# A change to a kernel

A Trainium2 kernel in raw Bass. Each change is traced through the code before it is run; then its result is given, and at the end why.

## The inputs

From the reference program:

~~~python
D_MODEL = 2048
BATCH = 1
SEQ = 256
DEPTH = 1
DEC_BATCH = 8
DEC_SEQ = 1
PAST_LEN = 2048
PAGE_SIZE = 128
N_MEM = 256
CHUNK = 128
GMLP_GROUPS = 6
GMLP_GROUP_DIM = 128
GMLP_WIDTH = GMLP_GROUPS * GMLP_GROUP_DIM
POOL_WINDOWS = (2, 4, 8, 16)
POOL_GROUPS = len(POOL_WINDOWS)
POOL_GROUP_DIM = 192
POOL_WIDTH = POOL_GROUPS * POOL_GROUP_DIM
POOL_STATE = max(POOL_WINDOWS) - 1
XA_HEADS = 4
XA_HEAD_DIM = 128
XA_WIDTH = XA_HEADS * XA_HEAD_DIM
N_BRANCHES = 3
IN_WIDTH = 2 * GMLP_WIDTH + POOL_WIDTH + XA_WIDTH + N_BRANCHES * D_MODEL
SPLITS = (GMLP_WIDTH, 2 * GMLP_WIDTH, 2 * GMLP_WIDTH + POOL_WIDTH,
          2 * GMLP_WIDTH + POOL_WIDTH + XA_WIDTH)
N_EXPERT_GROUPS = 4
EXPERTS_PER_GROUP = 8
N_EXPERTS = N_EXPERT_GROUPS * EXPERTS_PER_GROUP
TOP_K = 2
D_EXPERT = 512
EPS = 1e-6
kernel_name = "hybrid_gmlp_pool_memxattn_hmoe_step"
_drawn_inputs = setup_inputs
def setup_inputs(seed: int = 0) -> dict:
    key = jax.random.key(seed)
    ks = iter(jax.random.split(key, 48))
    f32 = jnp.float32
    def nrm(shape, scale):
        return jax.random.normal(next(ks), shape, f32) * scale
    def gain(shape):
        return 1.0 + 0.05 * jax.random.normal(next(ks), shape, f32)
    G, E = N_EXPERT_GROUPS, EXPERTS_PER_GROUP
    return {
        "x_prompt": nrm((BATCH, SEQ, D_MODEL), 1.0),
        "x_sample": nrm((DEC_BATCH, DEC_SEQ, D_MODEL), 1.0),
        "mem_prompt": nrm((BATCH, N_MEM, D_MODEL), 1.0),
        "cache_mem_k": nrm((DEPTH, DEC_BATCH, N_MEM, XA_HEADS, XA_HEAD_DIM), 1.0),
        "cache_mem_v": nrm((DEPTH, DEC_BATCH, N_MEM, XA_HEADS, XA_HEAD_DIM), 1.0),
        "state_pool": nrm((DEPTH, DEC_BATCH, POOL_STATE, POOL_WIDTH), 1.0),
        "g_mix": gain((DEPTH, D_MODEL)),
        "w_in": nrm((DEPTH, D_MODEL, IN_WIDTH), D_MODEL ** -0.5),
        "ln_v_g": gain((DEPTH, GMLP_WIDTH)),
        "ln_v_b": nrm((DEPTH, GMLP_WIDTH), 0.02),
        "w_s": nrm((DEPTH, GMLP_GROUPS, CHUNK, CHUNK), CHUNK ** -0.5),
        "b_s": gain((DEPTH, GMLP_GROUPS, CHUNK)),
        "w_pool": nrm((DEPTH, POOL_GROUPS, POOL_GROUP_DIM, POOL_GROUP_DIM), POOL_GROUP_DIM ** -0.5),
        "pool_scale": gain((DEPTH, POOL_WIDTH)),
        "g_mem": gain((DEPTH, D_MODEL)),
        "w_mkv": nrm((DEPTH, D_MODEL, 2 * XA_WIDTH), D_MODEL ** -0.5),
        "w_br_a": nrm((DEPTH, GMLP_WIDTH, D_MODEL), GMLP_WIDTH ** -0.5),
        "w_br_b": nrm((DEPTH, POOL_WIDTH, D_MODEL), POOL_WIDTH ** -0.5),
        "w_br_c": nrm((DEPTH, XA_WIDTH, D_MODEL), XA_WIDTH ** -0.5),
        "w_o": nrm((DEPTH, D_MODEL, D_MODEL), D_MODEL ** -0.5),
        "g_ffn": gain((DEPTH, D_MODEL)),
        "w_rg": nrm((DEPTH, D_MODEL, G), D_MODEL ** -0.5),
        "b_rg": nrm((DEPTH, G), 0.01),
        "w_re": nrm((DEPTH, G, D_MODEL, E), D_MODEL ** -0.5),
        "b_re": nrm((DEPTH, G, E), 0.01),
        "w_gate": nrm((DEPTH, G, E, D_MODEL, D_EXPERT), D_MODEL ** -0.5),
        "w_up": nrm((DEPTH, G, E, D_MODEL, D_EXPERT), D_MODEL ** -0.5),
        "w_down": nrm((DEPTH, G, E, D_EXPERT, D_MODEL), D_EXPERT ** -0.5),
        "g_final": gain((D_MODEL,)),
    }
def setup_inputs(seed=0):
    import zlib
    import numpy as np
    out = dict(_drawn_inputs(seed))
    spreads = {}
    factors = {'ln_v_b': 2.935, 'b_re': 8.39}
    for name, (base, spread) in spreads.items():
        noise = np.random.default_rng([zlib.crc32(name.encode()), seed]).standard_normal(out[name].shape)
        drawn = base * np.exp(spread * noise) if base else spread * noise
        out[name] = __import__('jax').numpy.asarray(drawn.astype(out[name].dtype))
    for name, factor in factors.items():
        out[name] = (out[name] * factor).astype(out[name].dtype)
    return out
~~~

## The kernel

This version passes the check below. Parts that the changes do not touch are left out, as marked.

~~~python
import concourse.bass as bass
from concourse import mybir
from contextlib import ExitStack
F32 = mybir.dt.float32
F32R = mybir.dt.float32r
I32 = mybir.dt.int32
ALU = mybir.AluOpType
ACT = mybir.ActivationFunctionType
AX = mybir.AxisListType
P = 128
D = 2048
KT = D // P
TP, TS = 256, 8
T = TP + TS
TILES = ((0, P), (P, P), (TP, TS))
# ... lines 16 to 23 left out
NG, NE = 4, 8
NX = NG * NE
DE = 512
EPS = 1e-6
SCALE = float(DH) ** -0.5
CAP = 32
EPR = 4
ROUNDS = NX // EPR
CHUNK = 4096
CC = CHUNK // KT
FAR = 10000.0
N_MKV, N_Z, N_GRP = 4, 22, 8
N_OUT = N_Z + 8 * N_GRP
# ... lines 37 to 40 left out
Z_COLS = (768, 1024, 1280, 2304, 2560, 1536, 1792, 2048, 0, 256, 512)
GATE_COL = 2816
# ... lines 43 to 50 stand in the diff
def _span(count):
# ... lines 52 to 73 left out
A_O = _span(KT)
A_LT = _span(1)
# ... lines 76 to 83 stand in the diff
     w_re, b_re, expert_chunks, g_final) = io
    (y_prompt, y_sample, new_k, new_v, new_st_p, new_st_s, new_gv) = outs
    ctx = ExitStack()
    with ctx:
        def sb(name, n, dt=F32):
            return ctx.enter_context(nc.sbuf_tensor(name, [P, n], dt))
        def sem(name):
            return ctx.enter_context(nc.semaphore(name))
        arena = -(-nc.sbuf_base // 32) * 32
        ring = sb("ring", 4 * CHUNK + P)
        x_all = sb("x_all", 3 * D)
        trunk = sb("trunk", 3 * KT * T)
        side = sb("side", 17456)
        ident = sb("ident", P)
        small = sb("small", 272)
        npass_i = sb("npass_i", 1, I32)
        bank = [ctx.enter_context(nc.psum_tensor(f"bank{i}", [P, 512], F32)) for i in range(8)]
        def view(t, at, *dims):
            n = 1
            for d in dims:
                n *= d
            v = t[:, at:at + n]
            if len(dims) == 1:
                return v
            names = "abc"[:len(dims)]
            pat = f"p ({' '.join(names)}) -> p {' '.join(names)}"
            return v.rearrange(pat, **dict(zip(names, dims)))
# ... lines 111 to 121 left out
        at = 0
# ... lines 123 to 125 left out
        diff = view(side, 3 * BW, GG, T)
# ... lines 127 to 135 stand in the diff
        Pp = [[view(side, at + b * 512 + t * NM, NM) for t in range(2)] for b in range(2)]
# ... lines 137 to 168 left out
        UNIT0 = CHUNK + KT * T
# ... lines 170 to 175 left out
        three = [mg_hi_f, mg_lo_f, split_part("xn_hi", TRUNK0, KT * T),
                 split_part("br_hi", SIDE0 + 4096, KT * T), split_part("br_lo", SIDE0 + 4096 + KT * T, KT * T),
# ... lines 178 to 215 stand in the diff
        at += 36
        r8 = [view(side, at + 24 * i, 3, NE) for i in range(6)]
        at += 144
        r1 = [view(side, at + 3 * i, 3) for i in range(12)]
# ... lines 220 to 227 stand in the diff
        at += 9
        thr2 = view(side, at, 9)
# ... lines 230 to 251 stand in the diff
        gffnr = view(small, 228, KT)
        ssm, ssx, ssh = view(small, 60, 2), view(small, 62, 3), view(small, 65, 3)
        ssk = view(small, 136, 3, KT)
        eps_col, ssf, ss_most = view(small, 244, 1), view(small, 245, 3), view(small, 248, 3)
        ssh4 = view(small, 259, 3, 4)
        rm, rx, rh = view(small, 68, 2), view(small, 70, 3), view(small, 73, 3)
# ... lines 258 to 262 left out
        rc = view(small, 136, 4, 16)
# ... lines 264 to 270 stand in the diff
        cache_in = [sem("cache0_in"), sem("cache1_in")]
        kv_out, gv_out, st_out, y_out = sem("kv_out"), sem("gv_out"), sem("st_out"), sem("y_out")
        z_ready, z_done = sem("z_ready"), sem("z_done")
        aux_ready, aux_done = sem("aux_ready"), sem("aux_done")
        br_ready, merged = sem("br_ready"), sem("merged")
# ... lines 276 to 285 left out
        sq_blk, h_var, h_sqrt, lgt_ready, rows_last = (
            sem("sq_blk"), sem("h_var"), sem("h_sqrt"), sem("lgt_ready"), sem("rows_last"))
        sv_ready, sv_done, lg_ready = sem("sv_ready"), sem("sv_done"), sem("lg_ready")
# ... lines 289 to 302 stand in the diff
            if n < N_Z:
# ... lines 304 to 307 left out
        def lo_after(n, g=0):
            if n < POOL_LO:
                return lo_done, PIECES * (n + 1)
# ... lines 311 to 317 stand in the diff
        wmkv_v = w_mkv[0].rearrange("(p j) c -> p j c", j=KT)
# ... lines 319 to 322 left out
        chunk_v = expert_chunks.rearrange("r c p n -> p c r n")
        MKV_SLOT = (1, 0, 3, 2)
        def slot(s):
            return e_slot[s].rearrange("p (j c) -> p j c", j=KT)
        raw = [view(ring, b * KT * P, KT, P) for b in range(2)]
        def early_load(sp, n):
            c0 = Z_COLS[n // 2] + n % 2 * P
# ... lines 330 to 340 left out
        def _(sp):
# ... lines 342 to 358 left out
            with sp.Fori(0, N_GRP - 1) as g:
                for u in range(2, 10):
                    sp.wait_ge(*lo_after(N_Z + u - 2, g))
                    if u == 6:
                        sp.sem_inc(sp_step, 1)
                    if u in (6, 7):
# ... lines 365 to 374 stand in the diff
                elif n < N_OUT:
                    b = n - (N_OUT - 2)
                    branch_load(sp, slice(D - CC + b * P, D - CC + (b + 1) * P), b)
# ... lines 378 to 395 stand in the diff
                with sp.Fori(2, ROUNDS + 1) as r:
                    for c in range(ESLOTS, CPR + ESLOTS):
                        sp.wait_ge(e_used, k * (ROUNDS * CPR) + r * CPR + (c + 1 - 2 * CPR))
# ... lines 399 to 409 left out
            for i in range(4):
                t, cols = i // 2, slice(i % 2 * 1024, (i % 2 + 1) * 1024)
# ... lines 412 to 421 stand in the diff
            nc.gpsimd.memset(ident[:, :], 0.0).then_inc(pool_chain, 1)
            pool.wait_ge(pool_chain, 1)
# ... lines 424 to 429 stand in the diff
            pool.dma_start(wsN, w_s[0].rearrange("g i j -> i g j")).then_inc(const_in, 16)
            pool.dma_start(bs, b_s[0].rearrange("(o g) i -> o g i", o=1).to_broadcast([P, GG, P])).then_inc(const_in, 16)
# ... lines 432 to 497 left out
            pool.dma_start(lgb[:, NG:36], row(b_re[0].rearrange("g e -> (g e)"), P)).then_inc(router_in, 16)
            pool.wait_ge(sv_done, 1)
            nc.gpsimd.tensor_copy(br_hi, brT).then_inc(br_split, 1)
# ... lines 501 to 513 stand in the diff
                           allow_small_or_imprecise_dtypes=True).then_inc(tri_ok, 1)
            nc.gpsimd.iota(thr, pattern=[[CAP, 9]], base=0, channel_multiplier=0,
                           allow_small_or_imprecise_dtypes=True).then_inc(tri_ok, 1)
            nc.gpsimd.memset(ones, 1.0).then_inc(pool_chain, 1)
# ... lines 518 to 531 stand in the diff
# ... lines 532 to 534 left out
            def link(ins):
                chain[0] += 1
                ins.then_inc(act_chain, 1)
                act.wait_ge(act_chain, chain[0])
# ... lines 539 to 574 left out
            for n in range(Z_P, Z_U):
# ... lines 576 to 579 left out
                nc.scalar.activation(pT[:, n - Z_P, PAD:PAD + T], take_z(n)[:, 0:T], ACT.Copy).then_inc(z_done, 1)
            def row_squares(k):
# ... lines 582 to 588 stand in the diff
# ... lines 589 to 591 left out
                for t in range(2):
                    ins = nc.scalar.activation(Pp[hd % 2][t],
                                               ps[:, t * NM:(t + 1) * NM], ACT.Exp, bias=negm[:, t:t + 1],
                                               scale=SCALE, accum_out=rs[:, t:t + 1])
# ... lines 596 to 604 left out
            nc.scalar.activation(Ps[0:32, :], bank[2 + A_SS % AUX][0:32, 0:256], ACT.Exp, bias=snegm[0:32],
                                 scale=SCALE, accum_out=srs[0:32]).then_inc(exp_done, 1)
# ... lines 607 to 623 left out
            for k in range(KT):
                if k + 2 < KT:
                    split_hi(k % 2, raw_count(N_OUT + k + 2), (z_ready, Z_O + k + 1))
# ... lines 627 to 648 stand in the diff
                with act.Fori(0, ROUNDS) as r:
                    it = k * ROUNDS + r
                    act.wait_ge(e_used, it * CPR + (CREDIT + 8))
# ... lines 652 to 680 stand in the diff
            def link(ins):
                chain[0] += 1
                ins.then_inc(dve_chain, 1)
                dve.wait_ge(dve_chain, chain[0])
# ... lines 685 to 897 left out
            with dve.Fori(0, N_GRP) as g:
                for u in range(2, 8):
                    split_lo(N_Z + u, g)
                for b in range(2):
# ... lines 902 to 919 left out
                    V.tensor_tensor(mg_lo_f[:, bass.ds(g * (2 * T) + b * T, T)], gp[:, 0, :],
                                    mg_hi_f[:, bass.ds(g * (2 * T) + b * T, T)], ALU.subtract).then_inc(merged, 1)
            def take_rows(k):
# ... lines 923 to 934 stand in the diff
                    take_rows(k)
            dve.wait_ge(lg_ready, KT)
            V.tensor_copy(lgT[0:36, :], bank[7][0:36, 0:T]).then_inc(lgt_ready, 1)
# ... lines 938 to 1000 left out
            V.tensor_reduce(npf[:, 1:2], thr2, AX.X, ALU.add).then_inc(aux_done, 1)
            dve.wait_ge(aux_done, A_POS + 1)
# ... lines 1003 to 1010 stand in the diff
            link(V.tensor_scalar(den, dm, 1.0, None, ALU.add))
# ... lines 1012 to 1017 left out
            for p1, t0, t1 in ((P, 0, 2), (TS, 2, 3)):
                n = t1 - t0
                hot = ohg[0:p1, t0:t1].unsqueeze(3).to_broadcast([p1, n, NG, NE])
                V.tensor_tensor(comb[0:p1, t0:t1], hot, esel[0:p1, t0:t1].unsqueeze(2).to_broadcast([p1, n, NG, NE]),
# ... lines 1022 to 1027 stand in the diff
            npass = dve.value_load(npass_i[0:1, 0:1], min_val=1, max_val=9)
            with dve.Fori(0, npass) as k:
# ... lines 1030 to 1046 stand in the diff
                    slot_weights(bass.ds(r * EPR + EPR, EPR))
                    dve.wait_ge(silu_done, it + 1)
                    dve.wait_ge(e_used, it * CPR + (CREDIT + 16))
# ... lines 1050 to 1058 stand in the diff
                dve.wait_ge(p_step, k * (ROUNDS + 1) + (ROUNDS + 2))
# ... lines 1060 to 1079 stand in the diff
            scale_last(0).then_inc(y_final, 1)
# ... lines 1081 to 1086 left out
        def _(pe):
            mm, tr = nc.tensor.matmul, nc.tensor.transpose
# ... lines 1089 to 1130 left out
            def stay_busy(n, b=1):
                for _ in range(n):
                    mm(bank[b][:, 0:P], ident[:, :], ident[:, :], start=True, stop=True)
# ... lines 1134 to 1284 left out
            with pe.Fori(0, N_GRP) as g:
# ... lines 1286 to 1289 left out
                for b in range(2):
# ... lines 1291 to 1294 left out
                    ins.then_inc(br_ready, 1)
            pe.wait_ge(merged, 2 * N_GRP)
# ... lines 1297 to 1304 stand in the diff
                mm(bank[7][0:36, 0:T], wr[:, k, :], hgT[:, k % 2, :], start=k == 0, stop=k == KT - 1).then_inc(lg_ready, 1)
            def beside(k):
                def rows(j):
# ... lines 1308 to 1324 left out
            for t, (t0, cnt) in enumerate(TILES):
                ins = tr(ps[0:cnt, t * 36:(t + 1) * 36], lgT[0:36, t0:t0 + cnt], ident[0:36, 0:36])
# ... lines 1327 to 1335 stand in the diff
            mm(ps[:, 0:4 * NX], tri, sel4, start=True, stop=False)
            for u in range(3):
# ... lines 1338 to 1350 stand in the diff
            gather(0, 0, 0)
# ... lines 1352 to 1357 stand in the diff
                    def eaux(q):
                        pe.wait_ge(aux_done, it * JPR + (A_E + q - 1))
# ... lines 1360 to 1384 stand in the diff
                                ins = tr(ps[:, t0:t0 + cnt], Pwf[0:cnt, t, :], ident[0:cnt, 0:cnt])
# ... lines 1386 to 1404 stand in the diff
                            for j in range(4):
                                ins = tr(ps[:, j * P:(j + 1) * P], h[:, j, :], ident[:, :])
                            ins.then_inc(aux_ready, 1)
                            pe.wait_ge(aux_done, it * JPR + (A_E + JOB_H + 1))
                        pe.wait_ge(full[s], it * expert_full(CPR - ESLOTS + c % ESLOTS) + (before[s] + expert_full(c)))
# ... lines 1410 to 1415 stand in the diff
                                if c < 16:
                                    j = 2 * (c % 8) + jj
                                    ins = mm(bank[c // 8][sl, :], xgT[:, j, sl], w[:, jj, e, :], start=j == 0, stop=j == KT - 1)
                                else:
                                    n, j = (c - 16) // 2, 2 * (c % 2) + jj
                                    ins = mm(bank[2 + n][sl, :], hT[:, j, sl], w[:, jj, e, :],
# ... lines 1422 to 1428 stand in the diff
        "w_rg", "b_rg", "w_re", "b_re", "expert_chunks", "g_final"]
# ... lines 1430 to 1450 left out
    arrays, ins, outs = {}, [], []
# ... lines 1452 to 1462 left out
~~~

## The check

Each version is built for the chip and then run in the instruction-level simulator with its race detector on. The run must end, and the outputs must be finite and agree with the reference within bounds. A version can fail by a data race, a semaphore race, a deadlock, NaN or inf, wrong values, a read of memory that it has not written, or a refusal by the build. The simulator fills memory that was never written with NaN and refuses most reads of bytes that still belong to an earlier tile.

## Change 1, to the kernel above

~~~diff
--- before.py
+++ after.py
@@ -43,8 +43,9 @@
 Z_V, Z_Q, Z_P, Z_U, Z_G = 8, 14, 18, 24, 30
 Z_O = Z_G + 6 * N_GRP
 Z_END = Z_O + 16
-ESLOTS = 6
-EORDER = (4, 5, 1, 0, 3, 2)
+ESLOTS = 8
+EORDER = (4, 5, 7, 6, 1, 0, 3, 2)
+EARLY = 5
 CPR = 24
 CREDIT = ESLOTS
 _n = 0
@@ -76,8 +77,13 @@
 A_POS = _span(1)
 A_E = _n
 AUX = 5
-JPR = 18
-JOB_G, JOB_PW, JOB_H, JOB_S, JOB_LATE, JOB_NEXT = (0, 1, 2, 3), 7, 8, (9, 13, 16), 4, 12
+JPR = 22
+JOB_LATE, JOB_PW, JOB_H, JOB_NEXT, JOB_S = 8, 11, 12, 13, (14, 17, 20)
+S0, G0 = 32, 64
+ACC = ((0, P, 0, P), (0, P, P, P), (S0, S0 + TS, TP - S0, S0 + TS))
+HRING = 4
+ROWS_AT = (0, P, 3 * P)
+GF_BANK = (0, 1, 5, 0)
 def branch_kernel(nc, io, outs):
     (x_prompt, x_sample, x_cols, mem_prompt, cache_k, cache_v, state_pool, g_mix, w_in, ln_v_g, ln_v_b,
      w_s, b_s, w_pool, pool_scale, g_mem, w_mkv, w_br_a, w_br_b, w_br_c, w_o, g_ffn, w_rg, b_rg,
@@ -127,9 +133,10 @@
         sg = side[:, 0:2 * 3 * T].rearrange(
             "p (b i t) -> p b i t", b=2, i=3)
         gp = view(side, 2 * 3 * T, 4, T)
-        hgT = view(side, 2 * 3 * T + 6 * T, 2, T)
-        lgT = view(side, 2 * 3 * T + 8 * T, T)
-        hcol = view(trunk, 0, KT, T)
+        hcol = view(side, 0, HRING, T)
+        hgT = view(side, 4 * T, 2, T)
+        lgT = view(side, 6 * T, T)
+        sq_rows = view(side, 7 * T, 3, P)
         at = 4096
         kvK = view(side, at, 2, 512)
         kvV = view(side, at + 1024, 2, 512)
@@ -178,38 +185,31 @@
                  split_part("xn_lo", CHUNK, KT * T)]
         mg_hi, mg_lo, xn_hi, br_hi, br_lo, xn_lo = [v.rearrange("p (j t) -> p j t", j=KT) for v in three]
         e_slot = {0: view(ring, 0, CHUNK), 1: view(ring, CHUNK, CHUNK), 2: view(ring, UNIT0 + CHUNK, CHUNK),
-                  3: view(ring, UNIT0, CHUNK), 4: view(side, 4096, CHUNK), 5: view(side, 8192, CHUNK)}
+                  3: view(ring, UNIT0, CHUNK), 4: view(side, 4096, CHUNK), 5: view(side, 8192, CHUNK),
+                  6: view(trunk, 0, CHUNK), 7: view(side, 12544, CHUNK)}
         y = view(side, 0, 4, 512)
         hs = view(side, 2048, 512)
         h = view(side, 2560, 4, P)
         hT = view(side, 3072, 4, P)
         PwT = view(side, 3584, T)
-        at = 12288
-        gfin = view(side, at, D)
-        at += D
-        P01 = side[:, at:at + 384].rearrange("p (t e c) -> p t e c", t=3, e=EPR)
-        P01f = view(side, at, 3, P)
-        at += 384
-        Pw = side[:, at:at + 384].rearrange("p (t e c) -> p t e c", t=3, e=EPR)
-        Pwf = view(side, at, 3, P)
-        at += 384
-        Pr = side[:, at:at + 384].rearrange("p (t e c) -> p t e c", t=3, e=EPR)
-        Prf = view(side, at, 3, P)
-        at += 384
+        at = 7 * T
+        beats = view(side, at, 192).rearrange("p (t i j) -> p t i j", t=3, i=NE)
+        at += 192
+        duel = view(side, at, 192).rearrange("p (t i j) -> p t i j", t=3, i=NE)
+        at += 192
+        far = view(side, at, 3, NX)
+        at += 3 * NX
+        before_me = view(side, at, NE, NE)
+        at += NE * NE
         tri = view(side, at, P)
         ones = view(side, at + P, P)
         at += 2 * P
         lg = view(side, at, 3, 36)
         at += 108
-        combx = view(side, at, 3, NX + EPR)
-        comb = combx[:, :, 0:NX].rearrange("p t (g e) -> p t g e", g=NG)
-        at += 108
         sel = side[:, at:at + 96].rearrange("p (t g e) -> p t g e", t=3, g=NG)
         self_ = view(side, at, 3, NX)
         sel4 = view(side, at, 4 * NX)
         at += 4 * NX
-        pos = view(side, at, 3, NX + EPR)
-        at += 108
         t32 = side[:, at:at + 96].rearrange("p (t g e) -> p t g e", t=3, g=NG)
         at += 96
         r4 = [view(side, at + 12 * i, 3, NG) for i in range(3)]
@@ -220,8 +220,6 @@
         at += 36
         cut1, cut2 = view(side, at, NE), view(side, at + NE, NE)
         at += 2 * NE
-        cidx = view(side, at, CAP)
-        at += CAP
         rev = view(side, at, NE)
         at += NE
         thr = view(side, at, 9)
@@ -230,22 +228,33 @@
         at += 9
         npf = view(side, at, 2)
         at += 2
-        assert at <= 4096 + 3 * KT * T
-        at = 4096 + 3 * KT * T
+        assert at <= 3584, at
+        at = 12288
+        combx = view(side, at, 3, NX + EPR)
+        comb = combx[:, :, 0:NX].rearrange("p t (g e) -> p t g e", g=NG)
+        at += 108
+        pos = view(side, at, 3, NX + EPR)
+        at += 108
+        cidx = view(side, at, CAP)
+        at += CAP
+        assert at <= 4096 + 2 * KT * T
+        at = 12544 + CHUNK
         wr = view(side, at, KT, 36)
-        at += 576
-        lgb = view(side, at, 36)
-        at += 36
+        lgb = view(side, at + 576, 36)
+        Pw = side[:, at:at + 384].rearrange("p (t e c) -> p t e c", t=3, e=EPR)
+        Pwf = view(side, at, 3, P)
+        at += 384
+        Pr = side[:, at:at + 384].rearrange("p (t e c) -> p t e c", t=3, e=EPR)
+        Prf = view(side, at, 3, P)
+        at += 384
         assert at <= 17456, at
-        beats = view(side, 0, 192).rearrange("p (t i j) -> p t i j", t=3, i=NE)
-        duel = view(side, 192, 192).rearrange("p (t i j) -> p t i j", t=3, i=NE)
-        far = view(side, 384, 3, NX)
-        before_me = view(side, 480, NE, NE)
-        acc = view(trunk, 0, 3, D)
+        acc2 = view(trunk, CHUNK, 2, D)
+        gfin = view(trunk, CHUNK + 2 * D, D)
+        xgT = view(trunk, CHUNK + 3 * D, KT, P)
+        P01 = trunk[:, CHUNK + 3 * D + KT * P:].rearrange("p (t e c) -> p t e c", t=3, e=EPR)
         hrow = x_all.rearrange("p (t j c) -> p t j c", t=3, j=KT)
-        xgT = view(trunk, 3 * D, KT, P)
-        sq_out = view(trunk, 3 * D + KT * P, 512)
-        sq_rows = view(side, 2 * 3 * T + 4 * T, 3, P)
+        def acc(t, c0, c1):
+            return acc2[:, t, c0:c1] if t < 2 else x[S0:S0 + TS, 2, c0:c1]
         gmixc, gmemc = view(small, 0, KT), view(small, 16, KT)
         pscale = view(small, 48, GG)
         w00 = view(small, 54, GG)
@@ -264,7 +273,7 @@
         wsum = view(small, 200, TS)
         tmp16 = view(small, 208, 16)
         smx, snegm, srs = view(small, 224, 1), view(small, 225, 1), view(small, 226, 1)
-        full = [sem(f"slot{i}_full") for i in range(6)]
+        full = [sem(f"slot{i}_full") for i in range(8)]
         mem_in, x_in = [sem("mem0_in"), sem("mem1_in")], sem("x_in")
         gcol_in, const_in, ln_in, pool_in = sem("gcol_in"), sem("const_in"), sem("ln_in"), sem("pool_w_in")
         state_in, router_in, gfin_in = sem("state_in"), sem("router_in"), sem("gfin_in")
@@ -289,14 +298,14 @@
         raw_full = [sem("raw0_full"), sem("raw1_full")]
         hi_done, lo_done, lo_pool, br_split, x_step = (
             sem("hi_done"), sem("lo_done"), sem("lo_pool"), sem("br_split"), sem("x_step"))
-        sp_step, gffnr_in, xcol_in = sem("sp_step"), sem("gffnr_in"), sem("xcol_in")
+        sp_step, gffnr_in, xcol_in = sem("sp_step"), sem("gffnr_in"), [sem("xcol0_in"), sem("xcol1_in")]
         lg_exp_in, lg_exp = sem("lg_exp_in"), sem("lg_exp")
         hg_ready, acc_ready, p_hot, x_zero = sem("hg_ready"), sem("acc_ready"), sem("p_hot"), sem("x_zero")
         tri_ok, sel_ready, np_ready = sem("tri_ok"), sem("sel_ready"), sem("np_ready")
         e_used, p_ready, p_step, silu_done, h_ready, y_ready = (
             sem("e_used"), sem("p_ready"), sem("p_step"), sem("silu_done"), sem("h_ready"), sem("y_ready"))
         sq_done, f_var, f_sqrt, f_rms = sem("sq_done"), sem("f_var"), sem("f_sqrt"), sem("f_rms")
-        half_full = sem("half_full")
+        half_full, gf_ready, gf_done = sem("half_full"), sem("gf_ready"), sem("gf_done")
         y_final, ya_final, fin_ready, fin_sq, y_zero = (
             sem("y_final"), sem("ya_final"), sem("fin_ready"), sem("fin_sq"), sem("y_zero"))
         def raw_count(n, g=0):
@@ -311,7 +320,7 @@
             if n < N_Z:
                 return lo_pool, PIECES * (n + 1 - POOL_LO)
             return lo_done, g * (8 * PIECES) + PIECES * (n + 1 - N_Z + POOL_LO)
-        before = {0: 16, 1: 16, 2: 16, 3: 16, 4: 0, 5: 0}
+        before = {0: 16, 1: 16, 2: 16, 3: 16, 4: 0, 5: 0, 6: 0, 7: 0}
         def expert_full(c):
             return sum(16 for k in range(c % ESLOTS, c + 1, ESLOTS))
         win_v = w_in[0].rearrange("(p j) c -> p j c", j=KT)
@@ -365,10 +374,17 @@
                         branch_load(sp, bass.ds(g * CC + (u - 6) * P, P), u - 6)
                     else:
                         gate_load(sp, g + u // 8, u % 8)
+            def residual(k):
+                sp.dma_start(hcol[:, k % HRING:k % HRING + 2, :], x_cols[:, k:k + 2, :]).then_inc(xcol_in[k // 2 % 2], 16)
+            def expert_load(c, round_of):
+                s = EORDER[c % ESLOTS]
+                if c < CPR - 1:
+                    sp.dma_start(e_slot[s].rearrange("p (o n) -> p o n", o=1), chunk_v[:, c, round_of, :]).then_inc(full[s], 16)
+                else:
+                    for part, signal in ((slice(0, CHUNK // 2), full[s]), (slice(CHUNK // 2, CHUNK), half_full)):
+                        sp.dma_start(e_slot[s][:, part].rearrange("p (o n) -> p o n", o=1),
+                                     chunk_v[:, c, round_of, part]).then_inc(signal, 16)
             for n in range(N_OUT - 6, N_OUT + 16):
-                if n == N_OUT + 1:
-                    sp.wait_ge(z_ready, Z_O)
-                    sp.dma_start(hcol, x_cols).then_inc(xcol_in, 16)
                 sp.wait_ge(*lo_after(n - 2))
                 if n < N_OUT - 2:
                     gate_load(sp, N_GRP - 1, n - (N_OUT - 8))
@@ -378,18 +394,22 @@
                 else:
                     k = n - N_OUT
                     sp.dma_start(raw[k % 2], wo_v[:, :, k * P:(k + 1) * P]).then_inc(raw_full[k % 2], 16)
-            def expert_load(c, round_of):
-                s = EORDER[c % ESLOTS]
-                if c < CPR - 1:
-                    sp.dma_start(e_slot[s].rearrange("p (o n) -> p o n", o=1), chunk_v[:, c, round_of, :]).then_inc(full[s], 16)
-                else:
-                    for part, signal in ((slice(0, CHUNK // 2), full[s]), (slice(CHUNK // 2, CHUNK), half_full)):
-                        sp.dma_start(e_slot[s][:, part].rearrange("p (o n) -> p o n", o=1),
-                                     chunk_v[:, c, round_of, part]).then_inc(signal, 16)
-            for c, (signal, count) in enumerate(((br_ready, 2 * N_GRP), (br_ready, 2 * N_GRP), (br_ready, 2 * N_GRP),
-                                                 lo_after(N_OUT + 15), (z_ready, Z_END - 1), (z_ready, Z_END))):
+                    if k == 2:
+                        sp.wait_ge(merged, 2 + 2 * N_GRP)
+                        residual(0)
+                        residual(2)
+                    if k >= 6 and k % 2 == 0:
+                        sp.wait_ge(aux_ready, A_O + k - 4)
+                        sp.wait_ge(hg_ready, k - 4)
+                        residual(k - 2)
+                    if 3 <= k < 3 + 2 * EARLY and k % 2:
+                        expert_load(k // 2 - 1, slice(0, 1))
+            sp.wait_ge(aux_ready, A_O + KT - 4)
+            sp.wait_ge(hg_ready, KT - 4)
+            residual(KT - 2)
+            for c, (signal, count) in enumerate((lo_after(N_OUT + 15), (z_ready, Z_END - 1), (z_ready, Z_END))):
                 sp.wait_ge(signal, count)
-                expert_load(c, slice(0, 1))
+                expert_load(EARLY + c, slice(0, 1))
             sp.wait_ge(np_ready, 1)
             npass = sp.value_load(npass_i[0:1, 0:1], min_val=1, max_val=9)
             with sp.Fori(0, npass) as k:
@@ -412,10 +432,10 @@
                 sp.wait_ge(y_final, i + 1)
                 if i == 3:
                     sp.wait_ge(ya_final, 1)
-                sp.dma_start(y_prompt[0, t * P:(t + 1) * P, cols], acc[:, t, cols]).then_inc(y_out, 16)
+                sp.dma_start(y_prompt[0, t * P:(t + 1) * P, cols], acc2[:, t, cols]).then_inc(y_out, 16)
             sp.wait_ge(y_final, 5)
             sp.wait_ge(ya_final, 2)
-            sp.dma_start(y_sample[:, 0, :], acc[0:TS, 2, :]).then_inc(y_out, 16)
+            sp.dma_start(y_sample[:, 0, :], acc(2, 0, D)).then_inc(y_out, 16)
             sp.wait_ge(y_out, 80)
         @block.gpsimd
         def _(pool):
@@ -424,6 +444,8 @@
             nc.gpsimd.affine_select(out=ident[:, :], in_=ident[:, :], compare_op=ALU.not_equal, fill=1.0, base=0,
                                     pattern=[[-1, P]], channel_multiplier=1).then_inc(id_ok, 1)
             nc.gpsimd.memset(x[:, 2, :], 0.0).then_inc(x_zero, 1)
+            pool.wait_ge(x_zero, 1)
+            pool.dma_start(x[G0:G0 + 1, 2, :], g_final.rearrange("(o n) -> o n", o=1)).then_inc(gfin_in, 16)
             for t in range(2):
                 pool.wait_ge(mem_in[t], 16)
             row = lambda a, n: a.rearrange("(o n) -> o n", o=1).to_broadcast([n, a.shape[0]])
@@ -501,13 +523,13 @@
             pool.wait_ge(br_split, 1)
             nc.gpsimd.tensor_tensor(br_lo, brT, br_hi, ALU.subtract).then_inc(br_split, 1)
             pool.wait_ge(br_ready, 2 * N_GRP)
+            pool.wait_ge(merged, 2 + 2 * N_GRP)
             nc.gpsimd.memset(comb, 0.0).then_inc(tri_ok, 1)
             nc.gpsimd.memset(sel4, 0.0).then_inc(tri_ok, 1)
             nc.gpsimd.iota(cut2, pattern=[[1, NE]], base=2 - (NE - 1), channel_multiplier=0,
                            allow_small_or_imprecise_dtypes=True).then_inc(tri_ok, 1)
             nc.gpsimd.iota(cut1, pattern=[[1, NE]], base=1 - (NE - 1), channel_multiplier=0,
                            allow_small_or_imprecise_dtypes=True).then_inc(tri_ok, 1)
-            pool.dma_start(gfin, row(g_final, P)).then_inc(gfin_in, 16)
             nc.gpsimd.iota(cidx, pattern=[[1, CAP]], base=0, channel_multiplier=0,
                            allow_small_or_imprecise_dtypes=True).then_inc(tri_ok, 1)
             nc.gpsimd.iota(rev, pattern=[[-1, NE]], base=NE, channel_multiplier=0,
@@ -518,14 +540,10 @@
             pool.wait_ge(pool_chain, 3)
             nc.gpsimd.affine_select(out=tri, in_=ones, compare_op=ALU.is_gt, fill=0.0, base=0,
                                     pattern=[[1, P]], channel_multiplier=-1).then_inc(tri_ok, 1)
-            pool.wait_ge(merged, 2 + 2 * N_GRP)
+            nc.gpsimd.memset(PwT, 0.0).then_inc(y_ready, 1)
             nc.gpsimd.affine_select(out=before_me, in_=ones[:, 0:NE * NE].rearrange("p (i j) -> p i j", i=NE),
                                     compare_op=ALU.is_gt, fill=0.0, base=0, pattern=[[1, NE], [-1, NE]],
                                     channel_multiplier=0).then_inc(tri_ok, 1)
-            pool.wait_ge(aux_ready, A_LT + 1)
-            nc.gpsimd.memset(PwT, 0.0).then_inc(y_zero, 1)
-            pool.wait_ge(y_zero, 1)
-            nc.gpsimd.memset(y[:, 3, :], 0.0).then_inc(y_ready, 1)
         @block.scalar
         def _(act):
             with nc.allow_non_contiguous_dma(reason="per-channel gains, 64 bytes a partition"):
@@ -582,7 +600,8 @@
                 act.wait_ge(aux_ready, A_O + k + 1)
                 ps = bank[2 + (A_O + k) % AUX]
                 for t, (_, n) in enumerate(TILES):
-                    nc.scalar.activation(sq_rows[0:n, t, :], ps[0:n, t * P:(t + 1) * P], ACT.Square, scale=D ** -0.5,
+                    c0 = ROWS_AT[t]
+                    nc.scalar.activation(sq_rows[0:n, t, :], ps[0:n, c0:c0 + P], ACT.Square, scale=D ** -0.5,
                                          accum_out=ssk[0:n, t, k:k + 1]).then_inc(sq_blk, 1)
             def exp_head(hd):
                 act.wait_ge(negm_ready, hd + 1 + (hd > 1))
@@ -627,22 +646,25 @@
                 act.wait_ge(z_done, Z_O + k + 1)
                 if k >= 2:
                     act.wait_ge(lg_ready, k - 1)
-                nc.scalar.activation(hgT[:, k % 2, :], hcol[:, k, :], ACT.Copy, scale=gffnr[:, k:k + 1]).then_inc(hg_ready, 1)
+                nc.scalar.activation(hgT[:, k % 2, :], hcol[:, k % HRING, :], ACT.Copy, scale=gffnr[:, k:k + 1]).then_inc(hg_ready, 1)
                 row_squares(k)
             act.wait_ge(h_var, 1)
             nc.scalar.activation(rh, ssh, ACT.Sqrt, bias=eps_col).then_inc(h_sqrt, 1)
             ps = bank[2 + (A_O + KT - 1) % AUX]
-            nc.scalar.activation(x[0:TS, 2, D - P:D], ps[0:TS, 2 * P:3 * P], ACT.Copy)
+            nc.scalar.activation(x[0:TS, 2, D - P:D], ps[0:TS, 3 * P:4 * P], ACT.Copy)
+            nc.scalar.activation(x[S0:S0 + TS, 2, D - P:D], ps[S0:S0 + TS, 2 * P:3 * P], ACT.Copy)
             nc.scalar.activation(x[:, 0:2, D - P:D], ps[:, 0:2 * P].rearrange("p (t c) -> p t c", t=2),
                                  ACT.Copy).then_inc(rows_last, 1)
             act.wait_ge(lg_exp_in, 1)
             nc.scalar.activation(r4[0], r4[0], ACT.Exp).then_inc(lg_exp, 1)
+            act.wait_ge(z_ready, Z_END)
+            for n in range(4):
+                act.wait_ge(gf_ready, n + 1)
+                nc.scalar.activation(gfin[:, n * 512:(n + 1) * 512], bank[GF_BANK[n]][:, :], ACT.Copy).then_inc(gf_done, 1)
             act.wait_ge(lg_exp_in, 2)
             nc.scalar.activation(r1[5], r1[5], ACT.Exp).then_inc(lg_exp, 1)
-            act.wait_ge(z_ready, Z_END)
-            act.wait_ge(aux_ready, A_LT + 1)
-            for t in range(3):
-                nc.scalar.activation(acc[:, t, :], x[:, t, :], ACT.Copy).then_inc(acc_ready, 1)
+            for t in range(2):
+                nc.scalar.activation(acc2[:, t, :], x[:, t, :], ACT.Copy).then_inc(acc_ready, 1)
             act.wait_ge(np_ready, 1)
             npass = act.value_load(npass_i[0:1, 0:1], min_val=1, max_val=9)
             with act.Fori(0, npass) as k:
@@ -652,29 +674,31 @@
                     nc.scalar.activation(hs, bank[0][:, :], ACT.Silu).then_inc(silu_done, 1)
                     for n in range(4):
                         act.wait_ge(e_used, it * CPR + (CREDIT + 18 + 2 * n))
+                        if n == 3:
+                            act.wait_ge(sq_done, it * 9 + 10)
                         nc.scalar.activation(y[:, n, :], bank[2 + n][:, :], ACT.Copy).then_inc(y_ready, 1)
                         if n == 0:
                             nc.scalar.activation(ssf[:, 2:3], eps_col, ACT.Sqrt)
-                        for t, (_, cnt) in enumerate(TILES):
+                        for t, (p0, p1, _, _) in enumerate(ACC):
                             if n == 3:
                                 break
                             q = 3 * n + t
                             act.wait_ge(aux_done, it * JPR + (A_E + JOB_S[n] + t + 1))
                             act.wait_ge(sq_done, it * 9 + (q + 1))
-                            nc.scalar.activation(sq_out[0:cnt, :], acc[0:cnt, t, n * 512:(n + 1) * 512], ACT.Square,
-                                                 scale=D ** -0.5, accum_out=ssh4[0:cnt, t, n:n + 1]).then_inc(sq_done, 1)
+                            nc.scalar.activation(y[p0:p1, 3, :], acc(t, n * 512, (n + 1) * 512), ACT.Square,
+                                                 scale=D ** -0.5, accum_out=ssh4[p0:p1, t, n:n + 1]).then_inc(sq_done, 1)
             act.wait_ge(f_var, 1)
-            for t, (_, cnt) in enumerate(TILES):
+            for t, (p0, p1, _, _) in enumerate(ACC):
                 act.wait_ge(fin_ready, t + 1)
-                nc.scalar.activation(sq_out[0:cnt, :], bank[2 + t][0:cnt, :], ACT.Square, scale=D ** -0.5,
-                                     accum_out=ssf[0:cnt, t:t + 1]).then_inc(fin_sq, 1)
+                nc.scalar.activation(y[p0:p1, t, :], bank[2 + t][p0:p1, :], ACT.Square, scale=D ** -0.5,
+                                     accum_out=ssf[p0:p1, t:t + 1]).then_inc(fin_sq, 1)
                 act.wait_ge(fin_sq, t + 1)
-                nc.scalar.activation(rx[0:cnt, t:t + 1], ssf[0:cnt, t:t + 1], ACT.Sqrt,
-                                     bias=ss_most[0:cnt, t:t + 1]).then_inc(f_sqrt, 1)
+                nc.scalar.activation(rx[p0:p1, t:t + 1], ssf[p0:p1, t:t + 1], ACT.Sqrt,
+                                     bias=ss_most[p0:p1, t:t + 1]).then_inc(f_sqrt, 1)
             act.wait_ge(f_rms, 2)
-            nc.scalar.activation(acc[:, 1, 1024:1536], acc[:, 1, 1024:1536], ACT.Copy, scale=rx[:, 1:2]).then_inc(ya_final, 1)
+            nc.scalar.activation(acc2[:, 1, 1024:1536], acc2[:, 1, 1024:1536], ACT.Copy, scale=rx[:, 1:2]).then_inc(ya_final, 1)
             act.wait_ge(f_rms, 3)
-            nc.scalar.activation(acc[0:TS, 2, 0:1536], acc[0:TS, 2, 0:1536], ACT.Copy, scale=rx[0:TS, 2:3]).then_inc(ya_final, 1)
+            nc.scalar.activation(acc(2, 0, 1536), acc(2, 0, 1536), ACT.Copy, scale=rx[S0:S0 + TS, 2:3]).then_inc(ya_final, 1)
         @block.vector
         def _(dve):
             chain = [0]
@@ -923,12 +947,13 @@
                 ps = take(A_O + k)
                 dve.wait_ge(sq_blk, 3 * (k + 1))
                 cols = slice(k * P, (k + 1) * P)
-                V.tensor_copy(x[0:TS, 2, cols], ps[0:TS, 2 * P:3 * P])
+                V.tensor_copy(x[0:TS, 2, cols], ps[0:TS, 3 * P:4 * P])
+                V.tensor_copy(x[S0:S0 + TS, 2, cols], ps[S0:S0 + TS, 2 * P:3 * P])
                 V.tensor_copy(x[:, 0:2, cols], ps[:, 0:2 * P].rearrange("p (t c) -> p t c", t=2)).then_inc(aux_done, 1)
-            dve.wait_ge(xcol_in, 16)
             for k in range(KT):
+                dve.wait_ge(xcol_in[k // 2 % 2], 16 * (k // 4 + 1))
                 dve.wait_ge(z_ready, Z_O + k + 1)
-                V.tensor_tensor(hcol[:, k, :], hcol[:, k, :], bank[k % 2][:, 0:T], ALU.add).then_inc(z_done, 1)
+                V.tensor_tensor(hcol[:, k % HRING, :], hcol[:, k % HRING, :], bank[k % 2][:, 0:T], ALU.add).then_inc(z_done, 1)
                 if k + 2 < KT:
                     split_lo(N_OUT + k + 2)
                 if k < KT - 1:
@@ -1003,8 +1028,8 @@
             V.tensor_copy(npass_i[:, :], npf[:, 1:2]).then_inc(np_ready, 1)
             def take_gather(q, base, job):
                 dve.wait_ge(aux_ready, base + (A_E + job + 1))
-                V.tensor_tensor(xgT[:, 4 * q:4 * q + 4, :], bank[7 - job % 2][:, :].rearrange("p (j t) -> p j t", j=4),
-                                gffnr[:, 4 * q:4 * q + 4].unsqueeze(2).to_broadcast([P, 4, P]), ALU.mult).then_inc(aux_done, 1)
+                V.tensor_tensor(xgT[:, 2 * q:2 * q + 2, :], bank[7 - job % 2][:, 0:2 * P].rearrange("p (j t) -> p j t", j=2),
+                                gffnr[:, 2 * q:2 * q + 2].unsqueeze(2).to_broadcast([P, 2, P]), ALU.mult).then_inc(aux_done, 1)
             take_gather(0, 0, 0)
             dve.wait_ge(lg_exp, 2)
             link(V.tensor_reduce(gsum, r4[0], AX.X, ALU.add))
@@ -1022,6 +1047,7 @@
                                 ALU.mult).then_inc(sel_ready, 1)
             dve.wait_ge(sel_ready, 4)
             slot_weights(slice(0, EPR))
+            V.memset(y[:, 3, :], 0.0).then_inc(y_zero, 1)
             link(V.tensor_scalar(pos[:, :, NX:NX + EPR], pos[:, :, 0:EPR], -float(CAP), None, ALU.add))
             link(V.tensor_copy(combx[:, :, NX:NX + EPR], combx[:, :, 0:EPR]))
             dve.wait_ge(np_ready, 1)
@@ -1030,17 +1056,16 @@
                 with dve.Fori(0, ROUNDS) as r:
                     it = k * ROUNDS + r
                     def add(n, job):
-                        for t, (_, cnt) in enumerate(TILES):
+                        for t, (p0, p1, _, _) in enumerate(ACC):
                             dve.wait_ge(aux_ready, it * JPR + (A_E + job + t + 1))
-                            xv = acc[0:cnt, t, n * 512:(n + 1) * 512]
-                            V.tensor_tensor(xv, xv, bank[7 - (job + t) % 2][0:cnt, :], ALU.add).then_inc(aux_done, 1)
-                    take_gather(1, it * JPR, JOB_G[1])
-                    take_gather(2, it * JPR, JOB_G[2])
-                    take_gather(3, it * JPR, JOB_G[3])
-                    dve.wait_ge(acc_ready, 3)
-                    for t, (_, cnt) in enumerate(TILES):
+                            xv = acc(t, n * 512, (n + 1) * 512)
+                            V.tensor_tensor(xv, xv, bank[7 - (job + t) % 2][p0:p1, :], ALU.add).then_inc(aux_done, 1)
+                    for q in range(1, 8):
+                        take_gather(q, it * JPR, q)
+                    dve.wait_ge(acc_ready, 2)
+                    for t, (p0, p1, _, _) in enumerate(ACC):
                         dve.wait_ge(aux_ready, it * JPR + (A_E + JOB_LATE + t + 1))
-                        V.tensor_copy(acc[0:cnt, t, 3 * 512:D], bank[2 + t][0:cnt, :]).then_inc(aux_done, 1)
+                        V.tensor_copy(acc(t, 3 * 512, D), bank[2 + t][p0:p1, :]).then_inc(aux_done, 1)
                     dve.wait_ge(aux_ready, it * JPR + (A_E + JOB_PW + 1))
                     V.tensor_copy(PwT, bank[7 - JOB_PW % 2][:, 0:T]).then_inc(aux_done, 1)
                     slot_hot(bass.ds(r * EPR + EPR, EPR), it + 2)
@@ -1050,9 +1075,9 @@
                     V.tensor_tensor(h.rearrange("s j p -> s (j p)"), hs, bank[1][:, :], ALU.mult).then_inc(h_ready, 1)
                     dve.wait_ge(aux_ready, it * JPR + (A_E + JOB_H + 1))
                     V.tensor_copy(hT.rearrange("p j s -> p (j s)"), bank[7 - JOB_H % 2][:, :]).then_inc(aux_done, 1)
+                    take_gather(0, it * JPR, JOB_NEXT)
                     dve.wait_ge(sq_done, it * 9 + 1)
                     add(0, JOB_S[0])
-                    take_gather(0, it * JPR, JOB_NEXT)
                     add(1, JOB_S[1])
                     add(2, JOB_S[2])
                 V.tensor_scalar(cidx, cidx, float(CAP), None, ALU.add).then_inc(p_step, 1)
@@ -1060,20 +1085,20 @@
             dve.wait_ge(sq_done, npass * (9 * ROUNDS) + 1)
             link(V.tensor_reduce(ss_most, ssh4[:, :, 0:3], AX.X, ALU.add))
             V.tensor_scalar(ss_most, ss_most, EPS, None, ALU.add).then_inc(f_var, 1)
-            dve.wait_ge(gfin_in, 16)
-            for t, (_, n) in enumerate(TILES):
-                link(V.tensor_tensor(acc[0:n, t, 0:1536], acc[0:n, t, 0:1536], gfin[0:n, 0:1536], ALU.mult))
+            dve.wait_ge(gf_done, 4)
+            for t, (p0, p1, _, _) in enumerate(ACC):
+                link(V.tensor_tensor(acc(t, 0, 1536), acc(t, 0, 1536), gfin[p0:p1, 0:1536], ALU.mult))
             def root(t):
-                n = TILES[t][1]
+                p0, p1, _, _ = ACC[t]
                 dve.wait_ge(f_sqrt, t + 1)
-                V.reciprocal(rx[0:n, t:t + 1], rx[0:n, t:t + 1]).then_inc(f_rms, 1)
+                V.reciprocal(rx[p0:p1, t:t + 1], rx[p0:p1, t:t + 1]).then_inc(f_rms, 1)
                 dve.wait_ge(f_rms, t + 1)
             def scale(t, c0, c1):
-                return V.tensor_scalar(acc[:, t, c0:c1], acc[:, t, c0:c1], rx[:, t:t + 1], None, ALU.mult)
+                return V.tensor_scalar(acc(t, c0, c1), acc(t, c0, c1), rx[:, t:t + 1], None, ALU.mult)
             def scale_last(t):
-                n = TILES[t][1]
-                return V.scalar_tensor_tensor(out=acc[0:n, t, 1536:D], in0=bank[2 + t][0:n, :], scalar=rx[0:n, t:t + 1],
-                                              in1=gfin[0:n, 1536:D], op0=ALU.mult, op1=ALU.mult)
+                p0, p1, _, _ = ACC[t]
+                return V.scalar_tensor_tensor(out=acc(t, 1536, D), in0=bank[2 + t][p0:p1, :], scalar=rx[p0:p1, t:t + 1],
+                                              in1=gfin[p0:p1, 1536:D], op0=ALU.mult, op1=ALU.mult)
             root(0)
             scale(0, 0, 1024).then_inc(y_final, 1)
             scale(0, 1024, 1536)
@@ -1297,8 +1322,8 @@
             def out_rows(k):
                 ps = aux(A_O + k)
                 pe.wait_ge(z_done, Z_O + k + 1)
-                for t, (t0, cnt) in enumerate(TILES):
-                    ins = tr(ps[0:cnt, t * P:(t + 1) * P], hcol[:, k, t0:t0 + cnt], ident[:, :])
+                for at, t0, cnt in ((0, 0, P), (P, P, P), (2 * P, TP - S0, S0 + TS), (3 * P, TP, TS)):
+                    ins = tr(ps[0:cnt, at:at + P], hcol[:, k % HRING, t0:t0 + cnt], ident[:, :])
                 ins.then_inc(aux_ready, 1)
             def logits(k):
                 pe.wait_ge(hg_ready, k + 1)
@@ -1327,9 +1352,16 @@
             ins.then_inc(aux_ready, 1)
             pe.wait_ge(rows_last, 1)
             pe.wait_ge(aux_done, A_O + KT)
-            for t, (_, cnt) in enumerate(TILES):
-                mm(bank[2 + t][0:cnt, :], ident[0:cnt, 0:cnt], x[0:cnt, t, 3 * 512:D], start=True, stop=False)
-            stay_busy(11)
+            pe.wait_ge(gfin_in, 16)
+            def gain_rows(n):
+                mm(bank[GF_BANK[n]][:, :], ident[:, G0:G0 + 1].to_broadcast([P, P]), x[:, 2, n * 512:(n + 1) * 512],
+                   start=True, stop=True).then_inc(gf_ready, 1)
+            gain_rows(0)
+            gain_rows(1)
+            for t, (_, _, _, cnt) in enumerate(ACC):
+                mm(bank[2 + t][0:cnt, :], ident[:, 0:cnt], x[:, t, 3 * 512:D], start=True, stop=False)
+            pe.wait_ge(aux_done, A_LT + 1)
+            gain_rows(2)
             pe.wait_ge(sel_ready, 2)
             pe.wait_ge(tri_ok, 9)
             ps = aux(A_POS)
@@ -1338,13 +1370,14 @@
                 ins = mm(ps[:, (u + 1) * NX:4 * NX].rearrange("p (t x) -> p t x", x=NX), ones,
                          self_[:, u, :].unsqueeze(1).to_broadcast([P, 3 - u, NX]), start=False, stop=u == 2)
             ins.then_inc(aux_ready, 1)
-            stay_busy(5)
+            pe.wait_ge(gf_done, 1)
+            gain_rows(3)
             def gather(q, base, job):
                 pe.wait_ge(aux_done, base + (A_E + job - 1))
                 ps = bank[7 - job % 2]
-                for jj in range(4):
+                for jj in range(2):
                     for t in range(3):
-                        ins = mm(ps[:, jj * P:(jj + 1) * P], hrow[:, t, 4 * q + jj, :], Prf[:, t, :],
+                        ins = mm(ps[:, jj * P:(jj + 1) * P], hrow[:, t, 2 * q + jj, :], Prf[:, t, :],
                                  start=t == 0, stop=t == 2)
                 ins.then_inc(aux_ready, 1)
             pe.wait_ge(p_step, 1)
@@ -1352,6 +1385,7 @@
             pe.wait_ge(np_ready, 1)
             npass = pe.value_load(npass_i[0:1, 0:1], min_val=1, max_val=9)
             pe.wait_ge(aux_done, A_E + 1)
+            pe.wait_ge(gf_done, 4)
             with pe.Fori(0, npass) as k:
                 with pe.Fori(0, ROUNDS) as r:
                     it = k * ROUNDS + r
@@ -1360,25 +1394,30 @@
                         return bank[7 - q % 2]
                     def scatter_late():
                         pe.wait_ge(y_ready, it * 4 + 1)
-                        for t, (t0, cnt) in enumerate(TILES):
+                        pe.wait_ge(y_zero, 1)
+                        for t, (_, _, t0, cnt) in enumerate(ACC):
                             mm(bank[2 + t][0:cnt, :], PwT[:, t0:t0 + cnt], y[:, 3, :], start=False,
                                stop=True).then_inc(aux_ready, 1)
                     def last_columns(t):
-                        cnt = TILES[t][1]
-                        mm(bank[2 + t][0:cnt, :], ident[0:cnt, 0:cnt], acc[0:cnt, t, 3 * 512:D], start=True, stop=False)
+                        cnt = ACC[t][3]
+                        rows = acc2[:, t, 3 * 512:D] if t < 2 else x[:, 2, 3 * 512:D]
+                        mm(bank[2 + t][0:cnt, :], ident[:, 0:cnt], rows, start=True, stop=False)
                     def scatter(n):
-                        for t, (t0, cnt) in enumerate(TILES):
+                        for t, (_, _, t0, cnt) in enumerate(ACC):
                             ps = eaux(JOB_S[n] + t)
                             if t == 0:
                                 pe.wait_ge(y_ready, it * 4 + (n + 2))
                             mm(ps[0:cnt, :], PwT[:, t0:t0 + cnt], y[:, n, :], start=True, stop=True).then_inc(aux_ready, 1)
                     for c in range(CPR):
                         s = EORDER[c % ESLOTS]
-                        if c == 6:
+                        if c == 1:
+                            pe.wait_ge(aux_done, it * JPR + (A_E + 1))
+                            gather(1, it * JPR, 1)
+                        if 1 <= c < 7:
+                            gather(c + 1, it * JPR, c + 1)
+                        if c == 7:
                             scatter_late()
-                        if c in (1, 3, 5):
-                            gather((c + 1) // 2, it * JPR, JOB_G[(c + 1) // 2])
-                        if c == 7:
+                        if c == 8:
                             ps = eaux(JOB_PW)
                             pe.wait_ge(p_ready, it + 1)
                             for t, (t0, cnt) in enumerate(TILES):
@@ -1386,19 +1425,18 @@
                             ins.then_inc(aux_ready, 1)
                         if c == 0:
                             pe.wait_ge(aux_done, it * JPR + (A_E + JOB_NEXT + 1 - JPR))
-                        if c in (2, 4, 6):
-                            pe.wait_ge(aux_done, it * JPR + (A_E + JOB_G[c // 2] + 1))
-                        if c == 19:
+                        elif c < 8:
+                            pe.wait_ge(aux_done, it * JPR + (A_E + c + 1))
+                        if c == 17:
                             pe.wait_ge(p_step, k * (ROUNDS + 1) + (r + 2))
                             gather(0, it * JPR, JOB_NEXT)
                         if c in (18, 20, 22):
                             scatter((c - 18) // 2)
-                        if c == 21:
+                        if c == 19:
                             pe.wait_ge(aux_done, it * JPR + (A_E + JOB_LATE + 3))
                             last_columns(0)
+                        if c == 21:
                             last_columns(1)
-                        if c == 23:
-                            last_columns(2)
                         if c == 16:
                             ps = eaux(JOB_H)
                             pe.wait_ge(h_ready, it + 1)
@@ -1410,6 +1448,7 @@
                         w = e_slot[s].rearrange("p (j e n) -> p j e n", e=EPR, j=2)
                         for jj in range(2):
                             if jj and c == CPR - 1:
+                                last_columns(2)
                                 pe.wait_ge(half_full, it * 16 + 16)
                             for e in range(EPR):
                                 sl = slice(e * CAP, (e + 1) * CAP)
@@ -1422,7 +1461,7 @@
                                              start=j == 0, stop=j == 3)
                         ins.then_inc(e_used, 1)
             pe.wait_ge(y_ready, npass * (4 * ROUNDS) + 1)
-            for t, (t0, cnt) in enumerate(TILES):
+            for t, (_, _, t0, cnt) in enumerate(ACC):
                 mm(bank[2 + t][0:cnt, :], PwT[:, t0:t0 + cnt], y[:, 3, :], start=False, stop=True).then_inc(fin_ready, 1)
 _INS = ["x_prompt", "x_sample", "x_cols", "mem_prompt", "cache_mem_k", "cache_mem_v", "state_pool", "g_mix", "w_in", "ln_v_g",
         "ln_v_b", "w_s", "b_s", "w_pool", "pool_scale", "g_mem", "w_mkv", "w_br_a", "w_br_b", "w_br_c", "w_o", "g_ffn",
~~~

### Trace

1. The diff, hunk by hunk:
- `ESLOTS` 6→8, a new `EORDER`, `EARLY = 5`; `JPR` 18→22 with new job numbers; `ACC`, `HRING`, `ROWS_AT`, `GF_BANK` added.
- `hcol` becomes a 4-deep ring at side 0. `hgT`, `lgT`, `sq_rows` and the router scratch move below side 3584; `comb`, `pos`, `cidx` go to 12288.
- Slots 6 (trunk 0) and 7 (side 12544) are added; `wr`, `lgb`, `Pw`, `Pr` go to side 16640 and up.
- `acc` becomes `acc2` plus `x[32:40, 2]`; `g_final` goes to `x[64, 2]`.
- `xcol_in` is split in two; `gf_ready` and `gf_done` are added.
- SP: `residual`, early expert loads. Pool: the `merged` wait moves earlier, and `PwT` is zeroed there.
- ACT: gain copies, squares into `y`. DVE: eight gathers, ring adds. PE: `gain_rows`, 40-row transposes, new job places.

2. Space in columns, T = 264. `hcol` 0..1056, `hgT` 1056..1584, `lgT` 1584..1848, `sq_rows` 1848..2232. `beats` and `duel` share 1848..2232, `far` 2232..2328, `before_me` 2328..2392, `tri` and `ones` end at 2648. Slots 4, 5, 7 are side 4096..8192, 8192..12288, 12544..16640. `comb`+`pos`+`cidx` = 108+108+32 = 248, ending at 12536. `Pw`, `Pr` end at 17408. Trunk: slot 6 0..4096, `acc2` ..8192, `gfin` ..10240, `xgT` ..12288, `P01` ..12672, which is exactly 3·16·264. Nothing live in the expert loop overlaps.

3. Are residual loads ordered? At k=2 SP waits `merged` 18 and loads blocks 0–1 and 2–3. At k=6 it waits `aux_ready` A_O+2 and `hg_ready` 2, then loads 4–5 over 0–1: the transposes and gain activations of 0 and 1 are done. At k=14 it loads 12–13 after counts of 10; the tail loads 14–15 after counts of 12. DVE waits `xcol_in[k // 2 % 2]` at `16 * (k // 4 + 1)`: block 4 needs 32 on semaphore 0, block 15 needs 64 on semaphore 1. The second load on a semaphore is issued only after consumers proved the first had landed, so no shared in-flight count arises. No cycle: raw 6 is issued before the k=6 wait, and blocks 0–3 suffice for `out_rows(1)`.

4. Early experts: k=3,5,7,9,11 load c=0..4 into slots 4,5,7,6,1. All follow the `merged` wait, when gate and branch products are finished; that covers `br_hi`, `br_lo`, `xn_hi` and `xn_lo`. c=5 (slot 0) waits for the last low split, c=6 and 7 (slots 3, 2) for `Z_END - 1` and `Z_END`, as those slots did before.

5. Expert counts: 24 chunks over 8 slots give three fills each, `expert_full(16 + i)` = 48. c=23 is index 7, slot 2, with its second half on `half_full`. In the SP loop r=2, c=8 waits 48+9−48 = 9, which is `CREDIT` 8 plus one consumed chunk. The line that grants the credit is left out; the ACT and DVE waits on `e_used` add `CREDIT`.

6. Jobs of one round: gathers 1–7, late 8–10, PW 11, H 12, NEXT 13, scatters 14–22; 22 jobs equals `JPR`. PE issues gathers 1 and 2 at c=1, 3–7 at c=2..6, late at 7, PW at 8, H at 16, NEXT at 17, scatters at 18, 20, 22. DVE takes them in the same order. Chunk c<8 waits A_E+c+1, hence its own `xgT` pair. Middle trip it=1: `gather(1)` waits A_E+23, which is every job of round 0.

7. Do gathers race with sample accumulation in `x[32:40, 2]`? Gather reads `hrow[:, 2, ...]`, all partitions. Late copies come after jobs 1–7; `add(0)` comes after job 13, which reads columns 0..255; the next `gather(1)` has the extra wait `it * JPR + (A_E + 1)`. Closed. Rows 32–39 and 64 must meet zero in `Pr`; `sel4` is zeroed over all partitions, but the `slot_hot` body is left out, so this is likely rather than shown.

8. `last_columns(2)` reads all of `x[:, 2, 1536:]` against `ident[:, 0:40]`; output row 32+i is accumulator row i, and `PwT[:, 224:264]` puts token 256+i there. All engine accesses to `x[:, 2, ...]` start at partition 0 or 32. Banks 2, 3, 4 are re-opened at c=19, 21, 23, after scatters that waited for `y0`, `y1`, `y2`. Closed by `pe.wait_ge(y_ready, it * 4 + (n + 2))`.

9. `y[:, 3, :]` as square scratch: a square waits for `aux_done` of an add, past the late scatters; the copy of n=3 waits `sq_done` it·9+10. The first late scatter waits `y_zero`. That memset touches side 1536..2048 only after the router readers, which sit earlier on DVE behind `link` waits or in completed waits. `hs` is first written after e_used CREDIT+8, and chunk 7 needs DVE's gather 7, past all routing. Closed.

10. `gain_rows`: a broadcast column 64 of the identity selects `x[64, 2]`, giving the gain in 128 rows. Banks 0 and 1 were drained. Could bank 5 collide with `aux(A_POS)`? The earlier code opened banks 2–4 before A_LT was drained and kept them through A_POS, so the consecutive A_LT and A_POS occupy 5 and 6; the new wait A_LT+1 frees 5. The second bank 0 use waits `gf_done` 1. `gfin` is written after `Z_END`, when `mg` is dead.

11. Cycle through ACT? ACT waits `gf_ready` 4 before the second Exp; PE's fourth gain needs `sel_ready` 2 and `tri_ok` 9. Pool gives nine increments. DVE waits `lg_exp` 2 only after `take_gather(0)`, past A_POS, so `sel_ready` 2 precedes it. No cycle.

12. Is `wr` at side 16640 safe when loaded early? Its old home was `4096 + 3 * KT * T` = 16768, which suggests an early buffer up to 16768, possibly `brT`. Both the view of `brT` and the `wr` load are left out. An overlap of 128 columns would be a data race; nothing printed shows it. This stays open.

13. `x[64, 2]` is written by DMA after `x_zero`. Early readers of `x` are left out; the printed row copies of the sample use rows 0–7 and 32–39. PE waits `gfin_in` 16 before its late full-height reads.

14. End: squares use `y` 0–2, free by then; rx, `gfin`, PSUM and acc agree on partitions 32–40; SP stores `acc(2, 0, D)` after `ya_final` 2.

15. Weighing: no printed line gives a certain fault. The riskiest new access is the DVE update of `x[32:40, 2]` beside full-height gather reads, closed by the added wait before `gather(1)`. The residual risk is an unseen overlap at side 16640..16768, which would surface as a data race. The forecast is a pass.

Verdict before the run: it passes the check (chance of passing: 66 in 100).

### Result

The version passed the check.

## Why change 1 passed

A near version failed with a data race:

~~~text
RaceCondition: Single-core race (core 0)
WRITE(side) without proper synchronization with prior op READ(side) which is PE instruction #5625, but this WRITE is only synchronized with PE instructions through #5623.
Prior Instruction I-5937 :  PE Matmult wait:S[aux_done]>=R[PE_tmp_5934] out=[dt.float32@bank7_set:[[512, 40], [1, 512]]] in=[dt.float32@side_set:[[17456, 128], [1, 512]], dt.float32@side_set+3808:[[17456, 128], [1, 40]]] start_tensor_calc=True stop_tensor_calc=True tile_size=(128, 64) tile_position=(0, 0)  update:S[aux_ready]++1
[cut]
~~~

From that version to this one:

~~~diff
--- before.py
+++ after.py
@@ -675,4 +675,6 @@
                     for n in range(4):
                         act.wait_ge(e_used, it * CPR + (CREDIT + 18 + 2 * n))
+                        if n == 3:
+                            act.wait_ge(sq_done, it * 9 + 10)
                         nc.scalar.activation(y[:, n, :], bank[2 + n][:, :], ACT.Copy).then_inc(y_ready, 1)
                         if n == 0:
@@ -684,5 +686,5 @@
                             act.wait_ge(aux_done, it * JPR + (A_E + JOB_S[n] + t + 1))
                             act.wait_ge(sq_done, it * 9 + (q + 1))
-                            nc.scalar.activation(y[p0:p1, n, :], acc(t, n * 512, (n + 1) * 512), ACT.Square,
+                            nc.scalar.activation(y[p0:p1, 3, :], acc(t, n * 512, (n + 1) * 512), ACT.Square,
                                                  scale=D ** -0.5, accum_out=ssh4[p0:p1, t, n:n + 1]).then_inc(sq_done, 1)
             act.wait_ge(f_var, 1)
~~~

The riskiest place is the squares' scratch, once in its own `sq_out`, now in `y`. All three tiles of `scatter(n)` read `y[:, n, :]`.

The near version squared into `y[p0:p1, n, :]`. The message names a matmul into 40 rows of `bank7`, reading 512 columns of `side` at 0 and 40 columns at 3808 = 3584 + 224. That is `scatter(0)`, t=2, job 16, reading `y[:, 0, :]`. Square t=0 waits `aux_done` at A_E+15 (round 0). `eaux(16)` also waits A_E+15, so one count releases both. Square t=1 waits A_E+16, which proves only tiles 0 and 1 of `scatter(0)`. Square t=2 waits A_E+17, which covers job 16. The message does not name the racing write, but the diff redirects only the squares, so it is one of the first two.

The passing version writes `y[p0:p1, 3, :]`. Its readers in the loop are the late scatters, jobs 8 to 10, already drained when A_E+15 is met. The n=3 copy into the same columns waits `sq_done, it * 9 + 10`, one initial count plus the nine squares of round `it`. The next `scatter_late` waits `y_ready` at 4·it+5, which that copy supplies, so it reads expert output. The deciding rule comes from the code and the message: a scratch write must follow every reader of the bytes, not just the one whose result was drained.

On a chip. No chip run of this version is shown, and a pass in the simulator leaves that open.

The trace in hindsight. The forecast was right. Step 9 decided it: it puts the squares after the late scatters and names the n=3 copy's wait on it·9+10. It did not ask which scatters still read `y` when a square starts, the point on which the near version failed, and step 15 ranked `x[32:40, 2]` as riskiest instead. One detail of step 6 is false: chunk 0 does not wait for A_E+c+1. It waits for the previous round's NEXT job, `A_E + JOB_NEXT + 1 - JPR` plus `it * JPR`, and round 0 relies on the A_E+1 wait before the loop. Chunk 0 still gets its own `xgT` pair, so the forecast does not change. Steps 5, 7, 10, 12 and 13 rested partly on left-out lines: the credit, `slot_hot`, the bank numbers, `brT` and early readers of `x`. The pass settles for the simulator the doubt over side 16640..16768 and the zero rows 32 to 39 and 64.

To carry over. When scratch output is moved into a buffer that several matmuls read, check that the awaited count covers the last of those reads, and that the buffer's next real writer waits for the scratch writes.
